# A change to a kernel

A Trainium2 kernel in raw Bass. Each change is traced through the code before it is run; then its result is given, and at the end why.

## The inputs

From the reference program:

~~~python
D_MODEL = 1024
BATCH = 1
SEQ = 1024
DEPTH = 2
N_EVEN = (DEPTH + 1) // 2
N_ODD = DEPTH // 2
DN_ALPHA = (2.0 * DEPTH) ** 0.25
DN_BETA = (8.0 * DEPTH) ** -0.25
RNN_WIDTH = D_MODEL // 2
RNN_HEADS = 8
RNN_HEAD_DIM = RNN_WIDTH // RNN_HEADS
CONV_WIDTH = 4
RG_C = 8.0
MLA_HEADS = 8
MLA_NOPE = 64
MLA_ROPE = 32
MLA_V = 64
MLA_Q_RANK = D_MODEL // 4
MLA_KV_RANK = D_MODEL // 8
MLA_WIDTH = MLA_HEADS * MLA_V
ROPE_THETA = 10000.0
Q_BLOCK = 128
AB_WIDTH = RNN_WIDTH + MLA_WIDTH
AB_IN = RNN_WIDTH + AB_WIDTH + MLA_Q_RANK + MLA_KV_RANK + MLA_ROPE
SSD_INNER = 2 * D_MODEL
SSD_HEAD_DIM = 64
SSD_HEADS = SSD_INNER // SSD_HEAD_DIM
SSD_GROUPS = 4
SSD_STATE = 128
SSD_CHUNK = 128
SSD_CONV_DIM = SSD_INNER + 2 * SSD_GROUPS * SSD_STATE
SSD_IN = SSD_INNER + SSD_CONV_DIM + SSD_HEADS
DEPTH_2 = 1
MIX_WIDTH = D_MODEL
ATTN_WIDTH = MIX_WIDTH // 2
SSM_WIDTH = MIX_WIDTH - ATTN_WIDTH
HEAD_DIM = 64
N_HEADS = ATTN_WIDTH // HEAD_DIM
BLOCK = 128
SSM_GROUP = 16
D_FF = 2816
def setup_inputs(seed=0):
    out = dict(first_inputs(seed))
    for name, value in second_inputs(seed + 1).items():
        if name != "x":
            out[name + "_2"] = value
    return out
def setup_inputs(seed=0):
    import zlib
    import numpy as np
    out = dict(_drawn_inputs(seed))
    spreads = {}
    factors = {'ab_conv_b': 2.693,
     'ab_gate_a_b': 8.0,
     'ab_gate_x_b': 8.0,
     'mla_q_norm': 8.0,
     'mla_kv_norm': 8.0,
     'ssd_conv_b': 4.148,
     'a_re_2': 200.0,
     'b_glu_2': 23.167,
     'ffn2_post_g_2': 3.542,
     'a_im_2': 33.296,
     'log_dt_2': 37.944,
     'b_re_2': 45.32,
     'b_im_2': 46.936,
     'c_re_2': 45.472,
     'c_im_2': 46.256}
    for name, (base, spread) in spreads.items():
        noise = np.random.default_rng([zlib.crc32(name.encode()), seed]).standard_normal(out[name].shape)
        drawn = base * np.exp(spread * noise) if base else spread * noise
        out[name] = __import__('jax').numpy.asarray(drawn.astype(out[name].dtype))
    for name, factor in factors.items():
        out[name] = (out[name] * factor).astype(out[name].dtype)
    return out
~~~

## The kernel

This version passes the check below. Parts that the changes do not touch are left out, as marked.

~~~python
import math
from contextlib import ExitStack
import numpy as np
import concourse.bass as bass
from concourse import mybir
F32 = mybir.dt.float32
F32R = mybir.dt.float32r
I32 = mybir.dt.int32
ALU = mybir.AluOpType
ACT = mybir.ActivationFunctionType
P = 128
SEQ = 1024
# ... lines 13 to 15 left out
HALF = 512
# ... lines 17 to 22 left out
SSD_INNER, SSD_HEADS, SSD_GROUPS, SSD_P = 2048, 32, 4, 64
# ... lines 24 to 31 left out
S5_GROUPS, S5_STATE, S5_CH = 32, 64, 16
S5_T = 8
S5_N = SEQ // S5_T
S5_Q = S5_GROUPS // 2
# ... lines 36 to 41 left out
SSD_AHEAD = 3
# ... lines 43 to 56 left out
MIX_HEAD = 6
B_MIX = B_FFN1 + FFN_BLOCKS
B_GLU = B_MIX + 16 + MIX_HEAD
# ... lines 60 to 64 left out
    at = 0
# ... lines 66 to 73 left out
class Steps:
    def __init__(self, eng, sem):
        self.eng, self.sem, self.n, self.i, self.per = eng, sem, 0, None, 0
# ... lines 77 to 80 left out
    def wait(self, mark=None):
        k = self.n if mark is None else mark
        self.eng.wait_ge(self.sem, k if self.i is None else k + self.i * self.per)
# ... lines 84 to 95 left out
def _build(nc, ctx, ins, out):
    sems = {}
    def sem(name):
        if name not in sems:
            sems[name] = ctx.enter_context(nc.semaphore(name))
        return sems[name]
    base = 16512
    def at(name, kib, shape, dt=F32):
        return nc.alloc_sbuf_tensor_at(name, shape, dt, offset=base + int(kib * 1024))
# ... lines 105 to 117 left out
    ACC = at("ACC", 32, [P, KT, SEQ])
    XH = at("XH", 64, [P, KT, SEQ], F32R)
# ... lines 120 to 122 left out
    T = [at(f"T{k}", 192 + 4 * k, [P, SEQ]) for k in range(3)]
# ... lines 124 to 139 left out
    PT = [at(f"PT{k}", 104 + 8 * k, [P, 2, SEQ]) for k in range(2)]
# ... lines 141 to 156 left out
    BTOK = at("BTOK", 152, [P, TT, P])
# ... lines 158 to 160 left out
    XTOK = at("XTOK", 176, [P, TT, GW])
# ... lines 162 to 174 left out
    UG = at("UG", 64, [P, S5_GROUPS, P])
    GP = at("GP", 80, [P, 2, S5_Q, P])
    TOE = at("TOE", 80, [P, S5_GROUPS, P])
    GIN = at("GIN", 96, [P, S5_Q, 2, P])
    RMT = at("RMT", 192, [P, S5_Q, S5_N])
    TMP = at("TMP", 154, [P, S5_Q // 2, S5_N])
    CA = at("CA", 112, [P, 2, S5_Q, S5_T + 1, S5_CH])
    RE = at("RE", 8, [P, S5_Q, S5_N])
    RI = at("RI", 16, [P, S5_Q, S5_N])
    REH, RIH = (at(n, 192 + 4 * k, [P, S5_Q // 2, S5_N]) for k, n in enumerate(("REH", "RIH")))
    RTH = at("RTH", 200, [P, S5_Q // 2, S5_N // 2])
    CAB = [at(f"CAB{k}", 180 + 4.5 * k, [P, 2, 4, S5_T + 1, S5_CH]) for k in range(2)]
    GPM = at("GPM", 32, [P, 2, S5_Q, P])
    SR = at("SR", 146, [P, S5_Q // 2, S5_N])
    SI = at("SI", 150, [P, S5_Q // 2, S5_N])
    K0S = at("K0S", 160, [16, S5_GROUPS, P])
    VR = at("VR", 48, [P, S5_Q, S5_N])
    VI = at("VI", 56, [P, S5_Q, S5_N])
    CTMP = at("CTMP", 189, [P, 4, S5_T + 1, S5_CH])
    GTMP = at("GTMP", 61, [P, 4, S5_T, S5_CH])
    PW = at("PW", 48, [P, 2, S5_T + 1, S5_Q])
    BB = at("BB", 50.5, [P, 2, S5_Q, S5_CH])
    CC = at("CC", 52.5, [P, 2, S5_Q, S5_CH])
    BR = at("BR", 54.5, [P, 2, S5_Q, S5_CH])
    BTMP = at("BTMP", 56.5, [P, S5_Q, S5_CH])
    RPW = at("RPW", 57.5, [P, 2, S5_T, S5_Q])
    CN = at("CN", 58.5, [P, 2, 4, S5_STATE])
    S5Y = at("S5Y", 64, [P, 4, SEQ])
    ZH = at("ZH", 128, [P, 4, SEQ], F32R)
    ZL = at("ZL", 144, [P, 4, SEQ], F32R)
    OB = at("OB", 64, [P, TT, SEQ])
    RL_X = at("RL_X", 96, [P, KT, SEQ])
    RL_A = at("RL_A", 140, [P, 4, SEQ])
    RL_B = at("RL_B", 172, [P, 4, SEQ])
    SQPS = [None] + [at(f"SQP{u}", 156 if u == 2 else 192, [P, 2, HALF]) for u in (1, 2, 3)]
    RPS = [None] + [at(f"RP{u}", 188 if u == 2 else 196, [P, 2, HALF]) for u in (1, 2, 3)]
    SQQ = [at("SQQ0", 204, [P, HALF]), at("SQQ1", 29.75, [P, HALF])]
    RPRE = T[2]
    SQB = at("SQB", 128, [P, KT, SEQ])
    RAW = [at(f"RAW{k}", 8 * k, [P, KT, 2 * P]) for k in range(2)]
    P1S, U3S, S1F, S2F = (at(n, 16 + 2 * k, [P, HALF]) for k, n in enumerate(("P1S", "U3S", "S1F", "S2F")))
    U2S, S3F = (at(n, 60 + 2 * k, [P, HALF]) for k, n in enumerate(("U2S", "S3F")))
# ... lines 217 to 223 left out
    PS = [ctx.enter_context(nc.psum_tensor(f"PS{k}", [P, 1024], F32)) for k in range(2)]
    PA = ctx.enter_context(nc.psum_tensor("PA", [P, 1024], F32))
    PB = ctx.enter_context(nc.psum_tensor("PB", [P, 1024], F32))
# ... lines 227 to 236 left out
    PS_READ = [sem(f"ps_read{s}") for s in range(2)]
    def times(b, i=None, per=0):
        n = b // 2 + 1
        return n if i is None else n + i * (per // 2)
    def load_block(sp, b, src, cols=1024, i=None, per=0, kt=KT, view=None):
# ... lines 242 to 244 left out
        for dst, part in (view(WS[:, s]) if view else [(WS[:, s, 0:cols].rearrange("p (k c) -> p k c", k=kt), src)]):
            sp.dma_start(dst, part).then_inc(W_LOADED[s], 16)
    def split_hi(act, b, i=None, per=0, cols=1024):
        if b >= B_END:
            return
        s, n = b % 2, times(b, i, per)
        act.wait_ge(W_LOADED[s], load_count(b, i, per))
        if i is not None or n > 1:
            act.wait_ge(BLOCK_DONE[s], n - 1)
        nc.scalar.activation(WH[:, s, 0:cols], WS[:, s, 0:cols], ACT.Copy).then_inc(W_HI[s], 1)
    def split_lo(dve, b, i=None, per=0, cols=1024):
# ... lines 256 to 259 left out
        nc.vector.tensor_tensor(WL[:, s, 0:cols], WS[:, s, 0:cols], WH[:, s, 0:cols].bitcast(F32),
                                ALU.subtract).then_inc(W_LO[s], 1)
# ... lines 262 to 271 left out
    def block_products(pe, b, hi, lo, kt=KT, i=None, per=0, after=None, width=P, h=None, ks=None):
        s, n = b % 2, times(b, i, per)
        ks = range(kt) if ks is None else ks
        if ks[0] == 0:
            pe.wait_ge(W_LO[s], n)
            if i is not None or n > 1:
                pe.wait_ge(PS_READ[s], n - 1)
        for k in ks:
            if after:
                after(k)
            terms = [(WH, hi), (WH, lo), (WL, hi)]
            for j, (w, x) in enumerate(terms):
                for c in ([half(0), half(1)] if h is None else [half(h)]):
                    last = nc.tensor.matmul(PS[s][0:width, c], w[:, s, k * width:(k + 1) * width], x[:, k, c],
                                            start=(k == 0 and j == 0), stop=(k == kt - 1 and j == 2))
        if ks[-1] == kt - 1:
            last.then_inc(BLOCK_DONE[s], 1)
# ... lines 289 to 296 left out
    def norm_squares(act, name, x, wait=None, i=None, bufs=T):
# ... lines 298 to 334 left out
        st(sel(out=IDENT[:], in_=IDENT[:], compare_op=ALU.not_equal, fill=1.0, base=0, pattern=[[-1, P]], channel_multiplier=1))
        st(sel(out=CMASK[:], in_=CMASK[:], compare_op=ALU.is_ge, fill=NEG, base=0, pattern=[[-1, P]], channel_multiplier=1))
        st(sel(out=GT[:], in_=ONES[:], compare_op=ALU.is_gt, fill=0.0, base=0, pattern=[[-1, P]], channel_multiplier=1))
        st(sel(out=LE[:], in_=ONES[:], compare_op=ALU.is_ge, fill=0.0, base=0, pattern=[[1, P]], channel_multiplier=-1))
# ... lines 339 to 346 left out
    def vec_loads():
        rows = lambda a: a.rearrange("(k p) -> p k", p=P)
        yield vec("conv_w", 0, 16).rearrange("p (t k) -> p t k", k=4), ins["ab_conv_w"][0].rearrange("k (t p) -> p t k", p=P)
        for name, src in (("conv_b", "ab_conv_b"), ("ga_b", "ab_gate_a_b"), ("gx_b", "ab_gate_x_b"), ("lam", "ab_lambda"),
                          ("qn", "mla_q_norm"), ("kvn", "mla_kv_norm"), ("ln1_g", "ab_ln_g"), ("ln1_b", "ab_ln_b"),
                          ("ln2_g", "ssd_ln_g"), ("ln2_b", "ssd_ln_b"), ("f1_pre", "ffn1_pre_g_2"),
                          ("f1_post", "ffn1_post_g_2"), ("m_pre", "mix_pre_g_2"), ("m_post", "mix_post_g_2"),
                          ("f2_pre", "ffn2_pre_g_2"), ("f2_post", "ffn2_post_g_2"), ("dsk", "d_skip_2"), ("bglu", "b_glu_2")):
# ... lines 355 to 361 left out
        for name, src in (("dtb", "ssd_dt_bias"), ("alog", "ssd_a_log"), ("ssd_d", "ssd_d")):
            yield vec(name, 0, SSD_HEADS), ins[src].broadcast_to([P, SSD_HEADS])
    def vecs_sync(eng):
        eng.dma_start(POSI[NOPE:NOPE + ROPE, :], ins["positions"].broadcast_to([ROPE, SEQ])).then_inc(VECS1, 16)
        for n, (d, s) in enumerate(vec_parts()):
            eng.dma_start(d, s, allow_slow_non_contiguous=True).then_inc(VECS1 if n < 8 else VECS, 16)
    def vec_parts():
        for dst, src in vec_loads():
# ... lines 370 to 388 left out
    def x_scalar(act):
        for t in range(TT):
            act.wait_ge(XCOP, 2 * t + 1)
            nc.scalar.activation(XH[:, :, t * P:(t + 1) * P], ACC[:, :, t * P:(t + 1) * P], ACT.Copy).then_inc(XHI, 1)
    def x_vector(dve, st):
        for t in range(TT):
            tok = slice(t * P, (t + 1) * P)
            dve.wait_ge(XTURNED, t + 1)
            nc.vector.tensor_copy(ACC[:, :, tok], PAB[t % 2][:].rearrange("p (k c) -> p k c", k=KT)).then_inc(XCOP, 1)
            dve.wait_ge(XHI, t + 1)
            nc.vector.tensor_tensor(XL[:, :, tok], ACC[:, :, tok], XH[:, :, tok].bitcast(F32), ALU.subtract).then_inc(X_OK, 1)
            dve.wait_ge(X_OK, t + 1)
            nc.vector.tensor_scalar(ACC[:, :, tok], ACC[:, :, tok], DN_ALPHA, None, ALU.mult).then_inc(XCOP, 1)
# ... lines 402 to 448 left out
        load_block(sp, KR_BLOCK, None, view=kr_view)
    def rope_tensor(pe):
        pe.wait_ge(X_OK, TT)
        nc.tensor.matmul(PB[:, 0:1], SM[0:1, 0:P], ONES[0:1, 0:1], start=True, stop=True)
        nc.tensor.matmul(PB[:, 1:2], SM[0:1, P:2 * P], ONES[0:1, 0:1], start=True, stop=True).then_inc(ROPE_F, 1)
# ... lines 454 to 484 left out
    def conv(st, dst, b, taps, bias, last_sem):
        v, src = nc.vector, PS[b % 2]
# ... lines 487 to 507 left out
    def in1_scalar(act, st):
        for j in range(16):
            b = B_IN + j
            if 7 <= j < 15:
# ... lines 512 to 514 left out
                nc.scalar.activation(G[:, j - 7], PS[b % 2][:], ACT.Silu).then_inc(PS_READ[b % 2], 1)
            if j == 15:
# ... lines 517 to 519 left out
                nc.scalar.activation(T[2][RR], PS[b % 2][RS_], ACT.Copy).then_inc(SMALL_A, 1)
# ... lines 521 to 539 left out
    def in1_vector(dve, st):
        dve.wait_ge(VECS1, N_VECS1)
        for j in range(16):
# ... lines 543 to 547 left out
            elif j < 7:
                nc.vector.tensor_copy(Y[:, j], PS[b % 2][:]).then_inc(PS_READ[b % 2], 1)
            elif j == 15:
# ... lines 551 to 555 left out
                nc.vector.tensor_tensor(Y[RR, 7], Y[RR, 7], T[2][RR], ALU.add).then_inc(PS_READ[b % 2], 1)
# ... lines 557 to 578 left out
    def rg_pool(pool):
        pool.wait_ge(XCOP, 2 * TT)
        pool.dma_start(XRES.rearrange("k p t -> p k t"), ACC[:]).then_inc(AX_STORED, 16)
# ... lines 582 to 607 left out
        for k, (dst, b) in enumerate(((RGR, "ga_b"), (RGI, "gx_b"))):
# ... lines 609 to 634 left out
    class Attention:
# ... lines 636 to 728 left out
        def copy_out(self, eng, v, s, c):
# ... lines 730 to 734 left out
            dst, src = PT[u % 2][:, s, c * HALF:c * HALF + w], PA[:, s * HALF:s * HALF + w]
# ... lines 736 to 809 left out
    SCORED, NEG_MAX, PROBS, WEIGHTED, OUT_READ = (sem("attention_" + n) for n in ("scored", "neg_max", "probs", "weighted", "out_read"))
# ... lines 811 to 901 left out
        tt = nc.vector.tensor_tensor
# ... lines 903 to 946 left out
        for part in range(3):
# ... lines 948 to 969 left out
        for part in range(3):
# ... lines 971 to 1128 left out
    def dt_vector(dve, st, part):
        v = nc.vector
        flat = lambda t: t[:].rearrange("p t h -> p (t h)")
# ... lines 1132 to 1215 left out
        src = CS_D[r:r + HPG, :].rearrange("h l -> (h l)").unsqueeze(0).broadcast_to([P, HPG * P])
        sp.dma_start(DEC[n % 2][:].rearrange("p h l -> p (h l)"), src).then_inc(CS_IN[n % 2], 16)
    def ssd_sync(sp):
        for j in range(SSD_AHEAD):
            ssd_load(sp, 0, "in", j)
        for g in range(SSD_GROUPS):
            after = ([(g + 1, "in", j) for j in range(SSD_AHEAD)] if g + 1 < SSD_GROUPS else []) + [(g, "out", m) for m in range(KT)]
# ... lines 1223 to 1238 left out
    def ssd_tensor(pe):
# ... lines 1240 to 1244 left out
        for g in range(SSD_GROUPS):
# ... lines 1246 to 1267 left out
            for m in range(KT):
                block_products(pe, SSD_AT[g, "out", m], YGH, YGL, kt=4,
                               after=(lambda k: pe.wait_ge(SYGL, 4 * g + k + 1)) if m == 0 else None)
# ... lines 1271 to 1275 left out
        src = conv_dst(f)
# ... lines 1277 to 1364 left out
    def ssd_copy(act, g, f):
        act.wait_ge(STURN, 5 * g + f + 1)
        dst = XTOK[:, :, f * P:(f + 1) * P] if f < 4 else BTOK[:]
# ... lines 1368 to 1449 left out
        tt = nc.gpsimd.tensor_tensor
# ... lines 1451 to 1493 left out
    def post_square(act, u, h, m):
# ... lines 1495 to 1500 left out
        dst = RPS[u][:, h] if m == 0 else SQPS[u][:, m % 2]
# ... lines 1502 to 1530 left out
    def pre_high(act, u, h, k):
# ... lines 1532 to 1541 left out
        dst = RPRE[:, c] if k == 0 else SQQ[k % 2][:]
# ... lines 1543 to 1665 left out
        for dst, src in parts:
# ... lines 1667 to 1713 left out
        src = HID_D[4 * n:4 * n + 4].rearrange("r p t -> p r t")
# ... lines 1715 to 1741 left out
        last = (b0 + 4 * FFN_HEAD - 2, b0 + 4 * FFN_HEAD - 1)
# ... lines 1743 to 1764 left out
        for t, src in enumerate((REH, RIH)):
# ... lines 1766 to 1814 left out
    def ffn_tensor(pe, turn, b0):
# ... lines 1816 to 1829 left out
        for part in range(2):
            for m in range(KT):
                block_products(pe, out_block(b0, part, m), Rows(part, "hi"), Rows(part, "lo"), kt=FFN_PARTS[part],
                               after=rows_ready(pe, turn, part) if m == 0 else None)
# ... lines 1834 to 1848 left out
    def token_sums_vector(dve, turn, part):
# ... lines 1850 to 1859 left out
        elif part == 1:
            for k in range(4):
                dve.wait_ge(T_BY_A, 12 * turn + 4 + k + 1)
                v.scalar_tensor_tensor(f(T3, k), ACC[:, 4 + k, HI_H], g(k), f(T3, k), ALU.mult, ALU.subtract).then_inc(T_BY_V, 1)
            for k in range(4):
                dve.wait_ge(T_BY_V, 17 * turn + 2 + k)
                v.scalar_tensor_tensor(f(T4, k), ACC[:, 4 + k, LO_H], g(k), f(T2, k), ALU.mult, ALU.subtract).then_inc(T_BY_V, 1)
        else:
            for k, name in enumerate(("T2", "T1", "T3", "T4")):
# ... lines 1869 to 1871 left out
                v.tensor_tensor(quad("lo", name), quad("f32", name), quad("hi", name).bitcast(F32), ALU.subtract).then_inc(T_BY_V, 1)
    def weight_sum(dve, turn, n, j):
# ... lines 1874 to 1882 left out
        dst, x, y, op = {S1: (S1F, "A21", "A22", ALU.add), S2: (S2F, S1F, "A11", ALU.subtract),
                         S3: (S3F, "A11", "A21", ALU.subtract), S4: (S1F, "A12", S2F, ALU.subtract)}[j]
        x, y = (raw_part(s, t) if isinstance(t, str) else wide(t) for t in (x, y))
        nc.vector.tensor_tensor(wide(dst), x, y, op).then_inc(W_SUM, 1)
    def piece_src(n, j):
        return wide(PIECE_SRC[j]) if j in PIECE_SRC else raw_part(n % 2, PIECE_RAW[j])
    def piece_hi(act, turn, n, j):
# ... lines 1890 to 1896 left out
        nc.scalar.activation(piece(PH, j), piece_src(n, j), ACT.Copy).then_inc(PIECE_HI, 1)
    def piece_lo(dve, turn, n, j):
        dve.wait_ge(PIECE_HI, 7 * (QUADS * turn + n) + j + 1)
        nc.vector.tensor_tensor(piece(PL, j), piece_src(n, j), piece(PH, j).bitcast(F32), ALU.subtract).then_inc(PIECE_LO, 1)
    def ffn_gated(act, b, f, n, last):
        g, u = b % 2, (b + 1) % 2
        act.wait_ge(PS_READ[g], times(b))
        c = half(f % 2)
        nc.scalar.activation(T[0][:, c], T[0][:, c], ACT.Silu).then_inc(GATE_SILU, 1)
# ... lines 1906 to 1925 left out
        for part in range(2):
# ... lines 1927 to 1933 left out
    def quads_scalar(act, turn, n, b0):
# ... lines 1935 to 1945 left out
        nc.scalar.activation(P1S[:], BANKS[s][0], ACT.Copy).then_inc(P1_KEPT, 1)
# ... lines 1947 to 1959 left out
    def ffn_hidden(dve, turn, b, f, h, last):
# ... lines 1961 to 1965 left out
        v.tensor_tensor(T[0][:, d], PS[g][:, c], RPRE[:, c], ALU.mult).then_inc(PS_READ[g], 1)
# ... lines 1967 to 1971 left out
        v.tensor_tensor(T[1][:, d], PS[u][:, c], RPRE[:, c], ALU.mult).then_inc(PS_READ[u], 1)
        dve.wait_ge(PS_READ[u], times(b + 1))
        dve.wait_ge(GATE_SILU, 8 * turn + n + 1)
        v.tensor_tensor(T[1][:, d], T[1][:, d], T[0][:, d], ALU.mult).then_inc(HID_RAW, 1)
        if not last:
            split_lo(dve, b + 3)
    def quads_vector(dve, st, turn, n, b0):
        v, tt = nc.vector, nc.vector.tensor_tensor
# ... lines 1980 to 1982 left out
        rows = gate_rows(i)
# ... lines 1984 to 2021 left out
        tt(rows[:, 3] if s == 0 else U3S[:], U3S[:], c, ALU.add).then_inc(SNAP, 1)
# ... lines 2023 to 2028 left out
        tt(rows[:, 0], a, r[0] if s == 0 else rows[:, 0], ALU.mult).then_inc(SNAP, 1)
# ... lines 2030 to 2033 left out
        tt(rows[:, 2] if s == 0 else U3S[:], P1S[:], b, ALU.add).then_inc(SNAP, 1)
        add(S4)
        dve.wait_ge(SNAP, 6 * g + 5)
        last = scaled(1, 0, r[0] if s == 0 else U3S[:])
# ... lines 2038 to 2044 left out
        tt(rows[:, 1] if s == 0 else U2S[:], U2S[:], c, ALU.add).then_inc(SNAP, 1)
# ... lines 2046 to 2054 left out
    def ffn_vector(dve, st, turn, b0):
# ... lines 2056 to 2079 left out
        for part in range(2):
            for m in range(KT):
# ... lines 2082 to 2084 left out
                (v.tensor_copy(ACC[:, m], ps) if part == 0 else v.tensor_tensor(ACC[:, m], ACC[:, m], ps, ALU.add)).then_inc(PS_READ[b % 2], 1)
# ... lines 2086 to 2093 left out
    def mix_block(j, h=0):
        return B_MIX + (h * MIX_HEAD + j if j < MIX_HEAD else MIX_HEAD + j)
# ... lines 2096 to 2105 left out
    def mix_tensor(pe):
# ... lines 2107 to 2113 left out
        for j in range(MIX_HEAD, 16):
            block_products(pe, mix_block(j), XH, XL)
            if j == 6:
                pe.wait_ge(S5L, 16 * 8)
# ... lines 2118 to 2121 left out
                last.then_inc(S5_PRODUCTS, 1)
            if 9 <= j < 13:
                f, b = j - 9, mix_block(j - 1)
                if f == 0:
                    pe.wait_ge(Q_RSTD, 4)
                    pe.wait_ge(S5_COPIES, S5CC + 2)
                pe.wait_ge(PS_READ[b % 2], times(b))
# ... lines 2129 to 2133 left out
    def mix_scalar(act, st):
# ... lines 2135 to 2141 left out
        for j in range(16):
# ... lines 2143 to 2145 left out
            if 9 <= j < 13:
                act.wait_ge(MVT, j - 8)
                nc.scalar.activation(MV[:, :, (j - 9) * P:(j - 8) * P], PAB[(j - 9) % 2][:].rearrange("p (t c) -> p t c", t=TT),
                                     ACT.Copy).then_inc(MVC, 1)
            if j == 6:
                act.wait_ge(S5_PRODUCTS, S5CT + 1)
                for r in range(2):
                    src = PA[0:64].rearrange("p (k q r c) -> p k q r c", k=2, q=S5_Q, r=2)[:, :, :, r]
                    nc.scalar.activation(CC[64 * r:64 * r + 64], src, ACT.Copy).then_inc(S5_COPIES, 1)
            if j == 15:
                act.wait_ge(SMALL_V, MULT1)
                nc.scalar.activation(LOGC[:], PA[:], ACT.Ln).then_inc(SMALL_A, 1)
    def by_place(t):
        return t.rearrange("p (n j) -> p n j", j=S5_T)
    def mix_dst(j):
        return MQ[:, j] if j < 4 else (MK[:, j - 4] if j < 8 else T[j % 2])
    def mix_vector(dve, st):
        tt = nc.vector.tensor_tensor
        for h in range(2):
            dve.wait_ge(Q_RSTD, 2 + h + 1)
            for j in range(MIX_HEAD):
                b, c = mix_block(j, h), half(h)
                dve.wait_ge(BLOCK_DONE[b % 2], times(b))
                tt(mix_dst(j)[:, c], PS[b % 2][:, c], RPRE[:, c], ALU.mult).then_inc(PS_READ[b % 2], 1)
# ... lines 2170 to 2172 left out
        for j in range(16):
            b = mix_block(j)
            if j >= MIX_HEAD:
# ... lines 2176 to 2186 left out
                i_.then_inc(PS_READ[b % 2], 1)
# ... lines 2188 to 2205 left out
    def dist_pool(pool):
        pool.wait_ge(MVT, 4)
        nc.gpsimd.iota(DISTI[:], pattern=[[-1, SEQ]], base=SEQ - P, channel_multiplier=1).then_inc(S5POOL, 1)
    def multiplicity(dve, st):
        v = nc.vector
        dve.wait_ge(S5POOL, 2)
        dve.wait_ge(MVC, 4)
        st.link(v.tensor_scalar(LOGI[:], DISTI[:], 3, None, ALU.bitwise_and))
        st.link(v.tensor_scalar(PA[:], LOGI[:], 0.0, None, ALU.is_equal))
        st.link(v.scalar_tensor_tensor(PA[:], DISTI[:], 512.0, PA[:], ALU.is_le, ALU.mult))
        st.link(v.tensor_scalar(LOGI[:], DISTI[:], 15, None, ALU.bitwise_and))
        st.link(v.tensor_copy(DIST[:], DISTI[:]))
        st.link(v.scalar_tensor_tensor(PB[:], LOGI[:], 0.0, PA[:], ALU.is_equal, ALU.add))
        st.link(v.scalar_tensor_tensor(PA[:], DIST[:], 128.0, PB[:], ALU.is_le, ALU.add))
        st.link(v.scalar_tensor_tensor(PB[:], DIST[:], 0.0, PA[:], ALU.is_ge, ALU.mult))
        st.link(v.tensor_scalar(PA[:], PB[:], 1.0, None, ALU.max))
        v.tensor_scalar(PB[:], PB[:], 1.0, -1.0, ALU.min, ALU.add).then_inc(SMALL_V, 1)
    def dil_pool(pool, st):
        for b in (mix_block(14), mix_block(15)):
            pool.wait_ge(PS_READ[b % 2], times(b))
        select_pool(pool, st)
    def dil_tensor(pe):
        for b in (mix_block(14), mix_block(15)):
            pe.wait_ge(PS_READ[b % 2], times(b))
        pe.wait_ge(MVC, 4)
        pe.wait_ge(SELECT, 2)
        dil.tensor(pe, 0, 32)
        for part in range(3):
            dil.norm_tensor(pe, 3, part)
    def dil_scalar(act):
        dil.scalar(act, 0, 32)
    def dil_bias(st, p, s):
        st.link(nc.vector.scalar_tensor_tensor(DBIAS[:, (2 * p + s) % 4], DIST[:], -(0.5 ** (2 * p + s + 1)) / DIL_SCALE, LOGC[:],
                                               ALU.mult, ALU.add))
    def dil_between(dve, st, v):
        p, k = divmod(v, TT)
        if p < 3 and k in (1, 2):
            dil_bias(st, p + 1, k - 1)
        if v == 4:
            dve.wait_ge(S5LD, 48)
    dil.between = dil_between
    def dil_vector(dve, st):
        for s in range(2):
            dil_bias(st, 0, s)
        dve.wait_ge(SPILLED, 64)
        dil.vector(dve, st, 0, 32)
        for part in range(3):
            dil.norm_vector(dve, 3, part)
    (S5L, S5POOL, S5TOE, UD, UGL, S5ROT, YD, S5ZH, MIXH) = (sem("s5_" + n) for n in (
# ... lines 2255 to 2263 stand in the diff
    S5YL = [sem(f"s5_y_loaded{h}") for h in range(2)]
    U_D = nc.dram_tensor("s5_u", [512, SEQ], F32, kind="Internal").ap()
    Y_D = nc.dram_tensor("s5_y", [512, SEQ], F32, kind="Internal").ap()
    def slot(k):
        return SM[:, 32 + 16 * k:48 + 16 * k]
    (ARE, AIM, DTS, XX, TH, RED, KK, SN, CM, EX, EM, CO, W1, W2, W3, W4, W5) = (slot(k) for k in range(17))
    def s5_half(t, k):
        return t[:, 16 * (k // 2):16 * (k // 2) + 16].rearrange("p (q r) m -> p q r m", r=2)[:, :, k % 2]
    def s5_bank(k):
        return (PA, PB, PS[0], PS[1])[k][:].rearrange("p (q m) -> p q m", q=8)
    def s5_rate_loads(eng):
        ld = lambda d, s: eng.dma_start(d, s, allow_slow_non_contiguous=True).then_inc(S5L, 16)
        ld(ARE, ins["a_re_2"][0].rearrange("(q r) p -> (r p) q", r=2))
        ld(AIM, ins["a_im_2"][0].rearrange("(q r) p -> (r p) q", r=2))
        ldt = ins["log_dt_2"].rearrange("o (q r) -> o r q", r=2)
        for r in range(2):
            ld(DTS[64 * r:64 * r + 64], ldt[:, r].broadcast_to([64, S5_Q]))
    def s5_parameter_loads(eng):
        eng.wait_ge(SPILLED, 64)
        eng.wait_ge(XLO_OK, 4 * KT)
        ld = lambda d, s: eng.dma_start(d, s, allow_slow_non_contiguous=True).then_inc(S5L, 16)
        for k, (b, c) in enumerate((("b_re_2", "c_re_2"), ("b_im_2", "c_im_2"))):
            ld(BR[:, k], ins[b][0].rearrange("(q r) p c -> (r p) q c", r=2))
            ld(CN[:, k], ins[c][0].rearrange("(t g) c p -> (g c) t p", t=4))
    def s5_inputs_pool(pool, st):
        tt = nc.gpsimd.tensor_tensor
        pool.wait_ge(SMALL_V, S5PW)
        shape = [P, 4, S5_T, S5_CH]
        for i in range(4):
            q = slice(4 * i, 4 * i + 4)
            a = [RPW[:, k, :, q].rearrange("p j q -> p q j").unsqueeze(3).broadcast_to(shape) for k in range(2)]
            b = [BB[:, k, q].unsqueeze(2).broadcast_to(shape) for k in range(2)]
            g = [GPM[:, k, q].rearrange("p q (j c) -> p q j c", j=S5_T) for k in range(2)]
            for out, x, y, op in ((g[0], (a[0], b[0]), (a[1], b[1]), ALU.subtract), (g[1], (a[0], b[1]), (a[1], b[0]), ALU.add)):
                st(tt(out, x[0], x[1], ALU.mult))
                st.link(tt(GTMP[:], y[0], y[1], ALU.mult))
                st.link(tt(out, out, GTMP[:], op))
# ... lines 2301 to 2326 stand in the diff
        st.link(tt(tmp, a[1], b[1], ALU.mult))
        st.link(tt(out[0], out[0], tmp, ALU.subtract))
        st.link(tt(out[1], a[0], b[1], ALU.mult))
        st.link(tt(tmp, a[1], b[0], ALU.mult))
        st.link(tt(out[1], out[1], tmp, ALU.add))
    def s5_rates_scalar(act, n):
        if n == 0:
            act.wait_ge(S5L, 16 * 4)
            nc.scalar.activation(DTS, DTS, ACT.Exp).then_inc(SMALL_A, 1)
        else:
            act.wait_ge(SMALL_V, S5R)
            for dst, src, f, sc in ((EX, XX, ACT.Exp, 1.0), (EM, XX, ACT.Tanh, 0.5), (SN, RED, ACT.Sin, 1.0), (CM, KK, ACT.Sin, 1.0)):
                nc.scalar.activation(dst, src, f, scale=sc).then_inc(SMALL_A, 1)
    def s5_rates(dve, st, n):
        v = nc.vector
        tt, stt, ts = v.tensor_tensor, v.scalar_tensor_tensor, v.tensor_scalar
        L = st.link
        def square(c):
# ... lines 2345 to 2347 left out
            L(tt(RED[:, c], W1[:, c], W2[:, c], ALU.subtract))
        def turns(h, ms):
            c = slice(8 * h, 8 * h + 8)
# ... lines 2351 to 2353 left out
            for m in ms:
                b = [t[:, c].unsqueeze(2).broadcast_to([P, S5_Q // 2, m]) for t in (RED, KK)]
# ... lines 2356 to 2387 left out
    def s5_outputs(dve, st, i):
        tt = nc.vector.tensor_tensor
        L, q = st.link, slice(4 * i, 4 * i + 4)
        if i == 0:
            dve.wait_ge(S5_COPIES, S5CC + 2)
# ... lines 2393 to 2405 left out
        nc.vector.scalar_tensor_tensor(im, im, -1.0, CTMP[:], ALU.mult, ALU.subtract).then_inc(S5P, 1)
    def s5_powers(dve, st, part):
        v = nc.vector
        tt, stt, ts = v.tensor_tensor, v.scalar_tensor_tensor, v.tensor_scalar
        L = st.link
        if part == 1:
            dve.wait_ge(S5L, 16 * 8)
# ... lines 2413 to 2429 left out
            L(tt(W4, W4, W5, ALU.subtract))
            L(tt(W4, W4, W2, ALU.mult))
        elif part == 2:
            over_c = lambda t: t.unsqueeze(2).broadcast_to([P, S5_Q, S5_CH])
            cmul(st, (BB[:, 0], BB[:, 1]), (over_c(W3), over_c(W4)), (BR[:, 0], BR[:, 1]), BTMP[:])
        else:
            for k in range(2 * part - 4, min(2 * part - 2, S5_T + 1)):
                cmul(st, (PW[:, 0, k], PW[:, 1, k]), (PW[:, 0, k - 1], PW[:, 1, k - 1]), (PW[:, 0, 1], PW[:, 1, 1]), W1)
            if part == 6:
                for k in range(S5_T):
                    L(v.tensor_copy(RPW[:, :, k], PW[:, :, S5_T - 1 - k]))
                v.tensor_copy(EP[:, 3:4], EP[:, 0:1]).then_inc(SMALL_V, 1)
    def s5_vector(dve, st):
        v = nc.vector
        tt, stt, ts = v.tensor_tensor, v.scalar_tensor_tensor, v.tensor_scalar
# ... lines 2445 to 2453 stand in the diff
            L(tt(flat(VR), flat(VR), sr, ALU.add))
            L(tt(flat(VI), pi[:], flat(RE), ALU.mult))
# ... lines 2456 to 2477 stand in the diff
            b = B_GLU + m
            dve.wait_ge(PS_READ[b % 2], times(b))
            tt(ACC[:, 4 + m], ACC[:, 4 + m], T[m % 2][:], ALU.mult).then_inc(S5_RESULTS, 1)
            split_lo(dve, b + 2, cols=cols_of(b + 2))
        for k in range(KT):
            dve.wait_ge(MIXH, k + 1)
            tt(XL[:, k], ACC[:, k], XH[:, k].bitcast(F32), ALU.subtract).then_inc(S5_RESULTS, 1)
        tail_vector(dve, 2, False)
    def s5_scalar(act, st):
        for k in range(4):
            act.wait_ge(S5_PRODUCTS, S5GT + k + 1)
            nc.scalar.activation(GIN[:, 4 * k:4 * k + 4].rearrange("p q r m -> p (q r m)"), PAB[k % 2][:], ACT.Copy).then_inc(S5_COPIES, 1)
# ... lines 2490 to 2506 stand in the diff
            if m >= 2:
                act.wait_ge(S5_RESULTS, S5GLU + m - 1)
            nc.scalar.activation(T[m % 2][:], PS[b % 2][:], ACT.Sigmoid, bias=vec("bglu", m)).then_inc(PS_READ[b % 2], 1)
            split_hi(act, b + 2, cols=cols_of(b + 2))
        for k in range(KT):
            if k >= 4:
                act.wait_ge(S5_RESULTS, S5GLU + k - 3)
            nc.scalar.activation(XH[:, k], ACC[:, k], ACT.Copy).then_inc(MIXH, 1)
        tail_scalar(act, st, 2)
    def s5_tensor(pe):
        pe.wait_ge(NORM_Y, 16)
        pe.wait_ge(S5LD, 48)
        for k in range(4):
            if k >= 2:
                pe.wait_ge(S5_COPIES, S5GIN + k - 1)
            for t in range(8):
# ... lines 2523 to 2531 stand in the diff
                        rows = slice(64 * r, 64 * r + 64)
                        last = nc.tensor.matmul(pair[r][0:16, t * P:(t + 1) * P], BB[rows, ri, 8 * h + t],
                                                CA[rows, ri, 8 * h + t, 0:S5_T].rearrange("p k c -> p (k c)"),
# ... lines 2535 to 2556 stand in the diff
                    for r in range(2):
# ... lines 2558 to 2568 stand in the diff
        for b in (mix_block(14), mix_block(15)):
            sp.wait_ge(BLOCK_DONE[b % 2], times(b))
        sp.dma_start(RE[:].rearrange("p (h q) n -> p h q n", h=2), RATE_D[0].rearrange("h p q n -> p h q n")).then_inc(S5LD, 16)
        sp.dma_start(RI[:].rearrange("p (h q) n -> p h q n", h=2), RATE_D[1].rearrange("h p q n -> p h q n")).then_inc(S5LD, 16)
        sp.wait_ge(S5POOL, 1)
# ... lines 2574 to 2584 stand in the diff
        for m in range(2 * KT):
            load_block(sp, B_MIXOUT + m, wo[:, :, (m % KT) * P:(m % KT + 1) * P])
    FTURN, FCOPY, OUT_DMA = sem("final_turned"), sem("final_copied"), sem("out_stored")
    OUT_BANKS = (PB, PB, PB, PB, PB, PS[0], PS[1], PA)
    def out_turn(pe, t):
        pe.wait_ge(XRDY, place(2, t // 4, KT - 1))
        if t in (1, 2, 3, 4):
            pe.wait_ge(FCOPY, t)
        if t in (5, 6):
            for b in (B_END - 2, B_END - 1):
                pe.wait_ge(PS_READ[b % 2], times(b))
        if t == 7:
            pe.wait_ge(P_RSTD, 6)
        for k in range(KT):
            last = nc.tensor.transpose(OUT_BANKS[t][:, k * P:(k + 1) * P], ACC[:, k, t * P:(t + 1) * P], IDENT[:])
        last.then_inc(FTURN, 1)
    def out_copy(act, t):
        act.wait_ge(FTURN, t + 1)
        nc.scalar.activation(OB[:, t], OUT_BANKS[t][:], ACT.Copy).then_inc(FCOPY, 1)
# ... lines 2604 to 2633 left out
        st = Steps(pool, sem("pool_steps"))
# ... lines 2635 to 2672 left out
        st = Steps(act, sem("act_steps"))
# ... lines 2674 to 2691 left out
        st = Steps(dve, sem("dve_steps"))
# ... lines 2693 to 2722 left out
~~~

## The check

Each version is built for the chip and then run in the instruction-level simulator with its race detector on. The run must end, and the outputs must be finite and agree with the reference within bounds. A version can fail by a data race, a semaphore race, a deadlock, NaN or inf, wrong values, a read of memory that it has not written, or a refusal by the build. The simulator fills memory that was never written with NaN and refuses most reads of bytes that still belong to an earlier tile.

## Change 1, to the kernel above

~~~diff
--- before.py
+++ after.py
@@ -2255,9 +2255,9 @@
         "parameters", "by_pool", "toeplitz", "u_stored", "u_loaded", "inputs_read", "y_stored", "gelu_and_high",
         "mixed_hi"))
     S5_PRODUCTS, S5_COPIES, S5_RESULTS = sem("s5_products"), sem("s5_copies"), sem("s5_results")
-    S5CT, S5GT, S5K, S5S, S5Yp = 0, 1, 5, 9, 11
+    S5CT, S5GT, S5S, S5K, S5Yp = 0, 1, 5, 7, 11
     S5CC, S5GIN, S5KC, S5YC = 0, 2, 6, 10
-    S5V, S5YU, S5ZL, S5GLU, MIXL = 0, 2, 6, 10, 14
+    S5V, S5YZ, S5GLU, MIXL = 0, 4, 12, 16
     S5P, S5SP, S5LD = sem("s5_parts"), sem("s5_parts_stored"), sem("s5_parts_loaded")
     RATE_D = nc.dram_tensor("s5_rates", [2, 2, P, S5_Q // 2, S5_N], F32, kind="Internal").ap()
     CA_D = nc.dram_tensor("s5_outputs", [P, 2, S5_Q, S5_T + 1, S5_CH], F32, kind="Internal").ap()
@@ -2301,26 +2301,32 @@
         nc.gpsimd.tensor_copy(EP[:, 4:5], EP[:, 0:1]).then_inc(S5POOL, 1)
     def s5_loads(eng):
         eng.dma_start(U_D.rearrange("(i p) t -> p i t", p=P), MU[:]).then_inc(UD, 16)
+        eng.wait_ge(S5_PRODUCTS, S5GT + 4)
+        nc.gpsimd.memset(TOE[:], 0.0).then_inc(S5POOL, 1)
+        toe_loads(eng)
+    def u_loads(eng):
         eng.wait_ge(WEIGHTED, 64)
         eng.wait_ge(OUT_READ, 16)
         eng.wait_ge(UD, 16)
         u = U_D.rearrange("(g c) (j n) -> j c g n", c=S5_CH, j=S5_T)
         for j in range(S5_T):
             eng.dma_start(UG[16 * j:16 * j + 16], u[j]).then_inc(UGL, 16)
-        eng.wait_ge(S5_PRODUCTS, S5GT + 4)
-        nc.gpsimd.memset(TOE[:], 0.0).then_inc(S5POOL, 1)
+    def toe_loads(eng):
         eng.wait_ge(S5POOL, 3)
-        eng.wait_ge(S5_COPIES, S5KC + 4)
-        for j in range(S5_T):
-            eng.dma_start(TOE[16 * j:16 * j + 16, :, 16 * j:], K0S[0:16, :, 0:P - 16 * j]).then_inc(S5TOE, 16)
-        y = Y_D.rearrange("(g c) (j n) -> j c g n", c=S5_CH, j=S5_T)
         for h in range(2):
             g = slice(16 * h, 16 * h + 16)
-            eng.wait_ge(S5_COPIES, S5YC + 2 * h + 2)
+            eng.wait_ge(S5_COPIES, S5KC + 2 * h + 2)
             for j in range(S5_T):
-                eng.dma_start(y[j][:, g], UG[16 * j:16 * j + 16, g]).then_inc(YD, 16)
-            eng.wait_ge(YD, 16 * S5_T * (h + 1))
-            eng.dma_start(S5Y[:, 2 * h:2 * h + 2], Y_D.rearrange("(i p) t -> p i t", p=P)[:, 2 * h:2 * h + 2]).then_inc(S5YL[h], 16)
+                eng.dma_start(TOE[16 * j:16 * j + 16, g, 16 * j:], K0S[0:16, g, 0:P - 16 * j]).then_inc(S5TOE, 16)
+    def y_stores(eng, k):
+        y = Y_D.rearrange("(g c) (j n) -> j c g n", c=S5_CH, j=S5_T)
+        g = slice(8 * k, 8 * k + 8)
+        eng.wait_ge(S5_COPIES, S5YC + 2 * k + 2)
+        for j in range(S5_T):
+            eng.dma_start(y[j][:, g], UG[16 * j:16 * j + 16, g]).then_inc(YD, 16)
+    def y_load(eng, k):
+        eng.wait_ge(YD, 16 * S5_T * (k + 1))
+        eng.dma_start(S5Y[:, k], Y_D[k * P:(k + 1) * P]).then_inc(S5YL[k % 2], 16)
     def cmul(st, out, a, b, tmp):
         tt = nc.vector.tensor_tensor
         st.link(tt(out[0], a[0], b[0], ALU.mult))
@@ -2445,9 +2451,9 @@
         L = st.link
         L(v.tensor_copy(RMT[:], XX.unsqueeze(2).broadcast_to([P, S5_Q, S5_N])))
         L(v.memset(RMT[:, :, 0:1], 0.0))
+        sr, si = SR[:].rearrange("p q n -> p (q n)"), SI[:].rearrange("p q n -> p (q n)")
         for h, (pr, pi) in enumerate(((PA, PB), (PS[0], PS[1]))):
             flat = lambda t: t[:, 8 * h:8 * h + 8].rearrange("p q n -> p (q n)")
-            sr, si = SR[:].rearrange("p q n -> p (q n)"), SI[:].rearrange("p q n -> p (q n)")
             dve.wait_ge(S5_PRODUCTS, S5S + h + 1)
             L(tt(flat(VR), pr[:], flat(RE), ALU.mult))
             L(tt(sr, pi[:], flat(RI), ALU.mult))
@@ -2456,22 +2462,22 @@
             tt(si, pr[:], flat(RI), ALU.mult).then_inc(S5ROT, 1)
             dve.wait_ge(S5ROT, h + 1)
             L(tt(flat(VI), flat(VI), si, ALU.subtract))
-            st(v.tensor_tensor_scan(sr, flat(RMT), flat(VR), 0.0, ALU.mult, ALU.add))
-            L(v.tensor_tensor_scan(si, flat(RMT), flat(VI), 0.0, ALU.mult, ALU.add))
-            part = lambda t, c: t[:, 8 * h:8 * h + 8, c]
+        for k in range(4):
+            q, w = slice(4 * k, 4 * k + 4), slice(4 * (k % 2), 4 * (k % 2) + 4)
+            flat = lambda t, c: t[:, c].rearrange("p q n -> p (q n)")
+            st(v.tensor_tensor_scan(flat(SR, w), flat(RMT, q), flat(VR, q), 0.0, ALU.mult, ALU.add))
+            L(v.tensor_tensor_scan(flat(SI, w), flat(RMT, q), flat(VI, q), 0.0, ALU.mult, ALU.add))
             for t in (VR, VI):
-                L(v.memset(part(t, slice(0, 1)), 0.0))
+                L(v.memset(t[:, q, 0:1], 0.0))
             old, new = slice(0, S5_N - 1), slice(1, S5_N)
-            cmul(st, (part(VR, new), part(VI, new)), (SR[:, :, old], SI[:, :, old]), (part(RE, old), part(RI, old)), TMP[:, :, old])
+            cmul(st, (VR[:, q, new], VI[:, q, new]), (SR[:, w, old], SI[:, w, old]), (RE[:, q, old], RI[:, q, old]), TMP[:, w, old])
             v.tensor_copy(EP[:, 3:4], EP[:, 0:1]).then_inc(S5_RESULTS, 1)
-        dve.wait_ge(S5_RESULTS, S5V + 2)
+        dve.wait_ge(S5_RESULTS, S5V + 4)
         for m in range(2):
             split_lo(dve, B_GLU + m, cols=512)
         for k in range(4):
-            if k % 2 == 0:
-                dve.wait_ge(S5YL[k // 2], 16)
+            dve.wait_ge(S5YL[k % 2], 16 * (k // 2 + 1))
             stt(S5Y[:, k], MU[:, k], vec("dsk", k), S5Y[:, k], ALU.mult, ALU.add).then_inc(S5_RESULTS, 1)
-        for k in range(4):
             dve.wait_ge(S5ZH, 2 * k + 2)
             tt(ZL[:, k], ACC[:, 4 + k], ZH[:, k].bitcast(F32), ALU.subtract).then_inc(S5_RESULTS, 1)
         for m in range(4):
@@ -2490,17 +2496,28 @@
         for k in range(4):
             act.wait_ge(S5_PRODUCTS, S5K + k + 1)
             nc.scalar.activation(s5_half(K0S, k)[0:16], s5_bank(k)[0:16], ACT.Copy).then_inc(S5_COPIES, 1)
-        for k in range(4):
-            act.wait_ge(S5_PRODUCTS, S5Yp + k + 1)
-            nc.scalar.activation(s5_half(UG, k), s5_bank(k), ACT.Copy).then_inc(S5_COPIES, 1)
-        act.wait_ge(S5_RESULTS, S5V + 2)
-        for m in range(2):
-            split_hi(act, B_GLU + m, cols=512)
-        for k in range(4):
-            act.wait_ge(S5_RESULTS, S5YU + k + 1)
+        def copy_y(k):
+            for r in range(2):
+                act.wait_ge(S5_PRODUCTS, S5Yp + 2 * k + r + 1)
+                dst = UG[:, 8 * k:8 * k + 8].rearrange("p (q r) m -> p q r m", r=2)[:, :, r]
+                src = s5_bank(2 * (k // 2) + r)[:, 4 * (k % 2):4 * (k % 2) + 4]
+                nc.scalar.activation(dst, src, ACT.Copy).then_inc(S5_COPIES, 1)
+        def gelu(k):
+            act.wait_ge(S5_RESULTS, S5YZ + 2 * k + 1)
             nc.scalar.activation(by_place(ACC[:, 4 + k]), S5Y[:, k].rearrange("p (j n) -> p n j", j=S5_T), ACT.Gelu_apprx_tanh).then_inc(S5ZH, 1)
             act.wait_ge(S5ZH, 2 * k + 1)
             nc.scalar.activation(ZH[:, k], ACC[:, 4 + k], ACT.Copy).then_inc(S5ZH, 1)
+        copy_y(0)
+        copy_y(1)
+        act.wait_ge(S5_RESULTS, S5V + 4)
+        for m in range(2):
+            split_hi(act, B_GLU + m, cols=512)
+        gelu(0)
+        copy_y(2)
+        gelu(1)
+        copy_y(3)
+        gelu(2)
+        gelu(3)
         for m in range(4):
             b = B_GLU + m
             act.wait_ge(BLOCK_DONE[b % 2], times(b))
@@ -2523,9 +2540,20 @@
                 q, ri = 4 * k + t // 2, t % 2
                 last = nc.tensor.transpose(PAB[k % 2][:, t * P:(t + 1) * P], GP[:, ri, q], IDENT[:])
             last.then_inc(S5_PRODUCTS, 1)
+        pe.wait_ge(UGL, 16 * S5_T)
+        pe.wait_ge(S5_COPIES, S5GIN + 4)
+        pairs = ((PA, PB), (PS[0], PS[1]))
+        for h, pair in enumerate(pairs):
+            for t in range(8):
+                q = 8 * h + t
+                for ri in range(2):
+                    for r in range(2):
+                        rows = slice(64 * r, 64 * r + 64)
+                        last = nc.tensor.matmul(pair[ri][rows, t * P:(t + 1) * P], GIN[:, q, ri, rows], UG[:, 2 * q + r], start=True, stop=True)
+            last.then_inc(S5_PRODUCTS, 1)
         pe.wait_ge(S5LD, 64)
-        pe.wait_ge(S5_COPIES, S5GIN + 4)
-        for h, pair in enumerate(((PA, PB), (PS[0], PS[1]))):
+        for h, pair in enumerate(pairs):
+            pe.wait_ge(S5ROT, h + 1)
             for t in range(8):
                 for ri in range(2):
                     for r in range(2):
@@ -2535,22 +2563,15 @@
                                                 start=(ri == 0), stop=(ri == 1))
                         if t == 7 and ri == 1:
                             last.then_inc(S5_PRODUCTS, 1)
-        pe.wait_ge(UGL, 16 * S5_T)
-        pe.wait_ge(S5_COPIES, S5KC + 4)
-        for h, pair in enumerate(((PA, PB), (PS[0], PS[1]))):
-            for t in range(8):
-                q = 8 * h + t
-                for ri in range(2):
-                    for r in range(2):
-                        rows = slice(64 * r, 64 * r + 64)
-                        last = nc.tensor.matmul(pair[ri][rows, t * P:(t + 1) * P], GIN[:, q, ri, rows], UG[:, 2 * q + r], start=True, stop=True)
-            last.then_inc(S5_PRODUCTS, 1)
-        pe.wait_ge(S5TOE, 16 * S5_T)
-        for h, pair in enumerate(((PA, PB), (PS[0], PS[1]))):
-            pe.wait_ge(S5_RESULTS, S5V + h + 1)
-            for t in range(8):
-                q = 8 * h + t
-                y = [pair[r][:, t * P:(t + 1) * P] for r in range(2)]
+        for k in range(4):
+            h, pair = k // 2, pairs[k // 2]
+            if k % 2 == 0:
+                pe.wait_ge(S5_COPIES, S5KC + 2 * h + 2)
+                pe.wait_ge(S5TOE, 16 * S5_T * (h + 1))
+            pe.wait_ge(S5_RESULTS, S5V + k + 1)
+            for t in range(4):
+                q, c = 4 * k + t, slice((4 * (k % 2) + t) * P, (4 * (k % 2) + t + 1) * P)
+                y = [pair[r][:, c] for r in range(2)]
                 for r in range(2):
                     nc.tensor.matmul(y[r], TOE[:, 2 * q + r], UG[:, 2 * q + r], start=True, stop=False)
                 for ri, s in enumerate((VR, VI)):
@@ -2558,11 +2579,11 @@
                         rows = slice(64 * r, 64 * r + 64)
                         last = nc.tensor.matmul(y[r], CA[rows, ri, q, 1:].rearrange("p k c -> p (k c)"), s[rows, q],
                                                 start=False, stop=(ri == 1))
-                        if t == 7 and ri == 1:
+                        if t == 3 and ri == 1:
                             last.then_inc(S5_PRODUCTS, 1)
-        pe.wait_ge(S5_COPIES, S5YC + 4)
+        pe.wait_ge(S5_COPIES, S5YC + 8)
         for m in range(4):
-            block_products(pe, B_GLU + m, ZH, ZL, kt=4, after=(lambda k: pe.wait_ge(S5_RESULTS, S5ZL + k + 1)) if m == 0 else None)
+            block_products(pe, B_GLU + m, ZH, ZL, kt=4, after=(lambda k: pe.wait_ge(S5_RESULTS, S5YZ + 2 * k + 2)) if m == 0 else None)
         tail_tensor(pe, 2, XH, XL, KT, lambda k: pe.wait_ge(S5_RESULTS, MIXL + k + 1))
     def s5_sync(sp):
         wg = ins["w_glu_2"][0].rearrange("(k p) c -> p k c", p=P)
@@ -2574,11 +2595,14 @@
         sp.dma_start(GP[:], GPM[:]).then_inc(S5LD, 16)
         for m in range(2):
             load_block(sp, B_GLU + m, wg[:, :, m * P:(m + 1) * P], cols=512, kt=4)
+        u_loads(sp)
         sp.wait_ge(S5LD, 48)
         sp.wait_ge(S5SP, 128)
-        sp.wait_ge(WEIGHTED, 64)
         sp.wait_ge(NORM_Y, 16)
         sp.dma_start(CA[:], CA_D).then_inc(S5LD, 16)
+        for k in range(4):
+            y_stores(sp, k)
+            y_load(sp, k)
         for m in range(2, 4):
             load_block(sp, B_GLU + m, wg[:, :, m * P:(m + 1) * P], cols=512, kt=4)
         wo = ins["w_mix_out_2"][0].rearrange("(k p) c -> p k c", p=P)
~~~

### Trace

1. Hunks in order.
   - Constants: S5S=5, S5K=7, S5Yp=11; S5V=0, S5YZ=4, S5GLU=12, MIXL=16.
   - Pool and SP helpers: `s5_loads` is cut into `u_loads`, `toe_loads`, `y_stores`, `y_load`. These touch UG, TOE, K0S, Y_D, S5Y and UGL, S5TOE, YD, S5YL.
   - DVE: rotation stays per half; scan and back-rotation go per quarter k (SR, SI, VR, VI, TMP); `stt` and ZL are interleaved.
   - ACT: y copies split into 8 (`copy_y`), with `gelu(k)` between them.
   - PE: state products before K products, then y per quarter, one 512-column bank per tensor.
   - PE tail: waits S5YC+8 and S5YZ+2k+2.
   - SP: `u_loads(sp)`, then the y traffic after the CA load.

2. S5_PRODUCTS counts: CC transpose 1, GP transposes 2..5, state products 6 and 7, K products 8..11 (r=0 and r=1 for each h), y products 12..19. DVE waits S5S+h+1 = 6, 7. The K copies wait 8..11. `copy_y(k)` waits 11+2k+r+1 = 12..19. All agree.

3. S5_COPIES: 2 CC, 4 GIN (to 6), 4 K (to 10), 8 y (to 18). `y_stores` waits 10+2k+2 = 12, 14, 16, 18, and PE finally waits 18. S5_RESULTS: 4 quarters, then `stt` 5, 7, 9, 11 and ZL 6, 8, 10, 12, GLU 13..16, XL 17..24. `gelu(k)` waits 4+2k+1, and the block products wait 4+2k+2. Counts close.

4. PSUM handover. State products for h=0 fill PA and PB after `pe.wait_ge(S5_COPIES, S5GIN + 4)`, so the transposes there have been copied. K products for h wait `S5ROT, h + 1`. That increment is on `tt(si, pr[:], flat(RI), ...)`, the last read of the pair. The y products wait S5KC+2h+2, the two copies of that pair. In a quarter, y uses columns 0:512 or 512:1024, a whole 2 KiB bank. `copy_y(0)` reads PA's first bank while PE moves to PB's first bank, then to the second banks. The r=0 increment sits on PA's last matmul of the quarter. No bank is shared. Only one group is open in a bank at a time, so start=True clears no live partial sum.

5. UG and S5Y. UG[:, 8k:8k+8] is 64+4k to 68+4k KiB, and S5Y[:, k] is exactly the same 4 KiB. `y_load(k)` waits YD 128(k+1), so the stores have read UG. `copy_y(k)` follows the TOE matmuls that read UG groups 8k..8k+7 (q=4k..4k+3). Closed.

6. YD: does one semaphore over four groups mix increments? SP issues group k+1 only after `eng.wait_ge(YD, 16 * S5_T * (k + 1))` in `y_load(k)`. Closed.

7. S5YL[k % 2]: loads 0 and 2 share one semaphore. Can load 2's increment meet the wait for 16? Load 2 needs YD 384, hence copies 15 and 16 in `copy_y(2)`, which ACT runs after `gelu(0)`. That needs S5_RESULTS 5, issued by DVE after its wait for 16. For k=3, `copy_y(3)` follows `gelu(1)`, which follows DVE's wait on S5YL[1]. Closed by the interleaving on ACT.

8. S5TOE: the pool issues eight DMAs for h=0 after S5_COPIES >= 8, then eight for h=1 after S5_COPIES >= 10, all `.then_inc(S5TOE, 16)`. PE waits `16 * S5_T * (h + 1)`, so 128 then 256. Can h=1 increments help to meet 128? Between the two groups the pool has only `eng.wait_ge(S5_COPIES, S5KC + 2 * h + 2)`. Copy 10 follows K product 11, which PE issues before any TOE wait. It depends on S5ROT 2, S5LD 64 and copies, never on a TOE DMA having landed. Nothing makes the first eight complete before the next eight are issued. No later gate helps either: PE's wait for 128 does not hold back the h=1 DMAs.

9. The Trainium skill's page on DMA bandwidth and descriptors says that two DMAs in flight on one semaphore can fill each other's count, and that DMAs of one queue are not ordered in completion. So 128 can be reached by part of h=0 plus part of h=1. PE would then read `TOE[:, 2 * q + r]` for q=0..7 with a row block not yet landed. The former code had one wait for all eight DMAs, so every increment was needed. By contrast, `sp.wait_ge(S5LD, 48)` stands before the fourth S5LD load. The count for h=0 is a wait that different increments can meet.

10. ZH against CA. CA starts at 112 KiB and holds 2·16·9·16·4 = 18432 bytes, so it ends at 130. ZH[:, 0] is 128..132. In CA, ri=1 begins at byte 9216 with 576 bytes per q. Byte 16384 falls in q=12, so q 12..15 of ri=1 reach past 128 KiB. `gelu(0)` writes ZH[:, 0] after `copy_y(1)`, with S5_RESULTS >= 5. PE's quarter k=3 reads those bytes and is known complete only at S5_PRODUCTS 19, awaited in `copy_y(3)`, later on ACT. DVE's `stt` for k=0 does not depend on y group 3. The accesses are unordered.

11. ACC against VR. ACC[:, 4+k] is 48+4k to 52+4k KiB; VR is 48..56 and VI 56..64. `gelu(0)` writes 48..52 = VR q 0..7, finished at product 15, which `copy_y(1)` awaited. `gelu(1)` writes 52..56 = VR q 8..15 after `copy_y(2)` only, while quarter 3 reads q 12..15 at 54..56. This is also unordered. `gelu(2)` and `gelu(3)` follow `copy_y(3)`, so VI is safe.

12. DVE quarters: SR and SI use window w, 4 q each, alternating. One engine uses them, with `st`/`L` waits between dependent steps. `st(...)`, the first scan of quarter k, writes the window used in quarter k-2, whose links were waited on. S5_RESULTS k+1 sits on an EP copy after a linked last add. CA is loaded before the y products, since S5LD 64 was awaited before the K products. Closed.

13. Deadlock: SP issues `u_loads` after the GP load and the B_GLU loads. PE needs S5LD 48, then UGL, whose source U_D is stored by the pool before the pool's wait for product 5. CA then follows. SP's y loop needs copies 12 onwards, which need TOE from the pool and no later SP load. GLU blocks 0 and 1 are already issued. No cycle appears.

14. Three unordered spots remain. The S5TOE count is met first: PE reaches it before the first y product, well before any gelu. The ZH/CA and ACC/VR overlaps come later, and they are data races independent of that count. The first failure to expect is the ambiguous wait on S5TOE, a semaphore race, with a data race as the nearest alternative.

Verdict before the run: it fails with a semaphore race (chance of passing: 4 in 100).

### Result

The version read memory that it had not written, or went out of bounds.

~~~text
RuntimeError: Attempt to read data for sbuf tensor BB_154 (id: 111) accessed memory that's potentially conflicting with
  - VR_149 (line 104, 
~~~

## Trying a fix

The message, cut after `VR_149 (line 104,`, refuses a read of `BB`; line 104 is the allocation in `at`. `BB` occupies 50.5 to 52.5 KiB and `VR` 48 to 56. Moving the state products first makes the K products wait for `S5ROT`, after `L(tt(flat(VR), pr[:], flat(RE), ALU.mult))` has overwritten `BB`. The moved `pe.wait_ge(S5ROT, h + 1)` loop set this off. The K operand needs bytes that survive rotation. A copy at 158 to 160 KiB, between `TMP` and `K0S`, keeps the new order. Steps 8, 10 and 11 also hold: the second TOE group needs the first group's count, and every gelu needs product 19 before writing over `CA` or `VR`. `y_load` gains an explicit order for its shared semaphores.

~~~diff
--- before.py
+++ after.py
@@ -195,4 +195,5 @@
     PW = at("PW", 48, [P, 2, S5_T + 1, S5_Q])
     BB = at("BB", 50.5, [P, 2, S5_Q, S5_CH])
+    BBK = at("BBK", 158, [P, 2, S5_Q, S5_CH])
     CC = at("CC", 52.5, [P, 2, S5_Q, S5_CH])
     BR = at("BR", 54.5, [P, 2, S5_Q, S5_CH])
@@ -2317,4 +2318,6 @@
             g = slice(16 * h, 16 * h + 16)
             eng.wait_ge(S5_COPIES, S5KC + 2 * h + 2)
+            if h == 1:
+                eng.wait_ge(S5TOE, 16 * S5_T)
             for j in range(S5_T):
                 eng.dma_start(TOE[16 * j:16 * j + 16, g, 16 * j:], K0S[0:16, g, 0:P - 16 * j]).then_inc(S5TOE, 16)
@@ -2327,4 +2330,6 @@
     def y_load(eng, k):
         eng.wait_ge(YD, 16 * S5_T * (k + 1))
+        if k >= 2:
+            eng.wait_ge(S5YL[k % 2], 16)
         eng.dma_start(S5Y[:, k], Y_D[k * P:(k + 1) * P]).then_inc(S5YL[k % 2], 16)
     def cmul(st, out, a, b, tmp):
@@ -2456,4 +2461,6 @@
             flat = lambda t: t[:, 8 * h:8 * h + 8].rearrange("p q n -> p (q n)")
             dve.wait_ge(S5_PRODUCTS, S5S + h + 1)
+            if h == 0:
+                L(v.tensor_copy(BBK[:], BB[:]))
             L(tt(flat(VR), pr[:], flat(RE), ALU.mult))
             L(tt(sr, pi[:], flat(RI), ALU.mult))
@@ -2504,4 +2511,5 @@
                 nc.scalar.activation(dst, src, ACT.Copy).then_inc(S5_COPIES, 1)
         def gelu(k):
+            act.wait_ge(S5_PRODUCTS, S5Yp + 8)
             act.wait_ge(S5_RESULTS, S5YZ + 2 * k + 1)
             nc.scalar.activation(by_place(ACC[:, 4 + k]), S5Y[:, k].rearrange("p (j n) -> p n j", j=S5_T), ACT.Gelu_apprx_tanh).then_inc(S5ZH, 1)
@@ -2559,5 +2567,5 @@
                     for r in range(2):
                         rows = slice(64 * r, 64 * r + 64)
-                        last = nc.tensor.matmul(pair[r][0:16, t * P:(t + 1) * P], BB[rows, ri, 8 * h + t],
+                        last = nc.tensor.matmul(pair[r][0:16, t * P:(t + 1) * P], BBK[rows, ri, 8 * h + t],
                                                 CA[rows, ri, 8 * h + t, 0:S5_T].rearrange("p k c -> p (k c)"),
                                                 start=(ri == 0), stop=(ri == 1))
~~~

`BBK` is filled after product 6 and before the first `VR` write, and the K products wait for a later DVE increment, so their operand is complete and intact. Product 19 needs no gelu, and the added DMA waits need only earlier DMAs, so no cycle appears and no count moves. The main risk is a left-out tensor still live at 158 to 160 KiB. A lesser one is another overlap, hidden by the first fault, from the earlier state products. Chance of passing: 77 in 100.

The patched version passed the check.

The run confirms `BBK` as a cure and finds nothing live at 158 KiB, which rested partly on left-out lines; it was not run on a chip. The wait `pe.wait_ge(S5ROT, h + 1)` was added, not moved: what the change moved is the loop of the state products, which now stands before the K products. The order for TOE, `S5YL`, `CA` and `VR` was not tested alone. The waits on `S5YL` repeat an order that step 7 had already found. "every gelu needs product 19" is false: `gelu(0)` writes `VR` q 0 to 7, free at product 15. Its first write gives up overlap with quarters 2 and 3; the wait could stand before its `ZH` copy and before `gelu(1)`.

## Why change 1 failed

The rule is the checker's: most reads may not touch bytes that another tensor has taken. Before the change, PE issued the K products ahead of the state products, and DVE awaits those before it writes VR. That order protected BB, and it needed no wait of its own.

A chip would be harmed too: by the code's order, it would multiply rotated states as if they were BB (not run).

The trace in hindsight. No step visited the BB read. Step 4 quoted the wait `S5ROT, h + 1` and used it only for PSUM. It did not ask what moving the K products past the rotation meant for their SBUF operands. Step 11 wrote down "VR is 48..56 and VI 56..64" but compared it only with ACC. The printed `BB` address and the K matmul would have shown the overlap.

Step 14 ranked S5TOE as met first. On PE the K products come before any TOE wait, so the overwritten operand is read earlier.

The patched version also orders the three spots of steps 8, 10 and 11. Whether the detector would have reported any of them was not run.

To carry over. When a change moves a consumer later past another stage, list every SBUF operand of the moved instruction and compare its byte range with each buffer that the overtaken stage writes. A wait that orders the PSUM handover can at the same time guarantee that an aliased SBUF operand is already gone.
